# Reordering small attention and RWKV score matmuls across row groups and banks, with a wider left pad on the activation tiles and new pacing constants

A Trainium2 kernel in Tile, reviewed for correctness before it was run.

## The reference

~~~python
import jax, jax.numpy as jnp
from jax import lax
import numpy as np
D_MODEL = 1024
BATCH = 1
SEQ = 1024
DEPTH = 2
CHUNK = 64
EPS = 1e-6
HEAD_DV = 64
RWKV_WIDTH = D_MODEL // 2
RWKV_HEADS = RWKV_WIDTH // HEAD_DV
RWKV_N = HEAD_DV
RWKV_DECAY_LORA = 64
RWKV_AAA_LORA = 64
RWKV_MV_LORA = 32
RWKV_GATE_LORA = 128
RWKV_GN_EPS = 64e-5
GLA_WIDTH = D_MODEL // 4
GLA_HEADS = GLA_WIDTH // HEAD_DV
GLA_DK = HEAD_DV // 2
GLA_GATE_LORA = 16
GLA_GATE_TAU = 16.0
RET_WIDTH = D_MODEL - RWKV_WIDTH - GLA_WIDTH
RET_HEADS = RET_WIDTH // HEAD_DV
RET_DK = HEAD_DV // 2
ROPE_BASE = 10000.0
MIX_WIDTH = RWKV_WIDTH + GLA_WIDTH + RET_WIDTH
IN_SIZES = (RWKV_WIDTH, RWKV_WIDTH, RWKV_WIDTH,
            GLA_HEADS * GLA_DK, GLA_HEADS * GLA_DK, GLA_WIDTH, GLA_WIDTH,
            RET_HEADS * RET_DK, RET_HEADS * RET_DK, RET_WIDTH, RET_WIDTH)
D_IN = sum(IN_SIZES)
D_FF = -(-8 * D_MODEL // (3 * 256)) * 256
kernel_name = 'hymba_rwkv7_gla_retnet_adaln_trunk'
def _token_shift(x):
    return jnp.pad(x, ((0, 0), (1, 0), (0, 0)))[:, :-1, :]
def _rmsnorm(x, g):
    x32 = x.astype(jnp.float32)
    y = x32 * lax.rsqrt(jnp.mean(x32 * x32, axis=-1, keepdims=True) + EPS)
    return (y * g.astype(jnp.float32)).astype(x.dtype)
def _head_layernorm(y, eps):
    mu = jnp.mean(y, axis=-1, keepdims=True)
    yc = y - mu
    return yc * lax.rsqrt(jnp.mean(yc * yc, axis=-1, keepdims=True) + eps)
def _rope_tables(seq):
    half = RET_DK // 2
    inv_freq = ROPE_BASE ** (-jnp.arange(half, dtype=jnp.float32) / half)
    ang = jnp.arange(seq, dtype=jnp.float32)[:, None] * inv_freq[None, :]
    return jnp.cos(ang), jnp.sin(ang)
def _rope(x, cos, sin):
    half = x.shape[-1] // 2
    x1, x2 = x[..., :half], x[..., half:]
    c, s = cos[None, :, None, :], sin[None, :, None, :]
    return jnp.concatenate([x1 * c - x2 * s, x2 * c + x1 * s], axis=-1)
def _rwkv7_mixer(h, r, k, v, v_first, mu_rkv, mu_x, w0, w1, w2, a0, a1, a2,
                 g1, g2, k_k, k_a, r_k, ln_g, ln_b, vres):
    f32 = jnp.float32
    h = h.astype(f32)
    B, S, _ = h.shape
    H, N = RWKV_HEADS, RWKV_N
    dh = _token_shift(h) - h
    xw = h + dh * mu_x[0]
    xa = h + dh * mu_x[1]
    xg = h + dh * mu_x[2]
    r = r + (_token_shift(r) - r) * mu_rkv[0]
    k = k + (_token_shift(k) - k) * mu_rkv[1]
    v = v + (_token_shift(v) - v) * mu_rkv[2]
    w = -jax.nn.softplus(-(w0 + jnp.tanh(xw @ w1) @ w2)) - 0.5
    decay = jnp.exp(-jnp.exp(w))
    a = jax.nn.sigmoid(a0 + (xa @ a1) @ a2)
    g = jax.nn.sigmoid(xg @ g1) @ g2
    kk = (k * k_k).reshape(B, S, H, N)
    kk = kk / jnp.maximum(jnp.sqrt(jnp.sum(kk * kk, axis=-1, keepdims=True)), 1e-12)
    k = k * (1.0 + (a - 1.0) * k_a)
    if vres is not None:
        mu_v, v0, v1, v2 = vres
        xv = h + dh * mu_v
        v = v + (v_first - v) * jax.nn.sigmoid(v0 + (xv @ v1) @ v2)
    def to_tm(t):
        return jnp.moveaxis(t.reshape(B, S, H, N), 1, 0)
    xs = (to_tm(r), to_tm(decay), to_tm(k), to_tm(v), jnp.moveaxis(kk, 1, 0), to_tm(a))
    def step(state, inp):
        r_t, w_t, k_t, v_t, kk_t, a_t = inp
        s_kk = jnp.einsum('bhvk,bhk->bhv', state, kk_t)
        state = (state * w_t[:, :, None, :]
                 - s_kk[..., None] * (kk_t * a_t)[:, :, None, :]
                 + v_t[..., None] * k_t[:, :, None, :])
        return state, jnp.einsum('bhvk,bhk->bhv', state, r_t)
    _, y = lax.scan(step, jnp.zeros((B, H, N, N), f32), xs)
    y = jnp.moveaxis(y, 0, 1)
    y = _head_layernorm(y, RWKV_GN_EPS).reshape(B, S, H * N) * ln_g + ln_b
    rh, kh, vh = (t.reshape(B, S, H, N) for t in (r, k, v))
    bonus = jnp.sum(rh * kh * r_k, axis=-1, keepdims=True) * vh
    return (y + bonus.reshape(B, S, H * N)) * g, v
def _gla_mixer(h, q, k, v, gate, a1, a2, ab, ln_g):
    f32 = jnp.float32
    h = h.astype(f32)
    B, S, _ = h.shape
    NC, H, DK, DV = S // CHUNK, GLA_HEADS, GLA_DK, HEAD_DV
    log_a = jax.nn.log_sigmoid((h @ a1) @ a2 + ab) / GLA_GATE_TAU
    def chunked(t, d):
        return t.reshape(B, NC, CHUNK, H, d).transpose(1, 0, 3, 2, 4)
    qc = chunked(q * DK ** -0.5, DK)
    kc = chunked(k, DK)
    vc = chunked(v, DV)
    bc = jnp.cumsum(chunked(log_a, DK), axis=3)
    b_end = bc[:, :, :, -1:, :]
    kv = jnp.einsum('nbhcd,nbhce->nbhde', kc * jnp.exp(b_end - bc), vc)
    def step(state, inp):
        kv_c, dec_c = inp
        return state * dec_c[..., None] + kv_c, state
    _, s_prev = lax.scan(step, jnp.zeros((B, H, DK, DV), f32), (kv, jnp.exp(b_end[:, :, :, 0, :])))
    inter = jnp.einsum('nbhcd,nbhde->nbhce', qc * jnp.exp(bc), s_prev)
    def intra(blk):
        q_, k_, v_, b_ = blk
        dec = jnp.exp(-jnp.abs(b_[:, :, :, None, :] - b_[:, :, None, :, :]))
        att = jnp.sum(q_[:, :, :, None, :] * k_[:, :, None, :, :] * dec, axis=-1)
        return jnp.einsum('bhnm,bhme->bhne', att, v_)
    o = inter + lax.map(intra, (qc, kc, vc, bc))
    o = o.transpose(1, 0, 3, 2, 4).reshape(B, S, H, DV)
    o = o * lax.rsqrt(jnp.mean(o * o, axis=-1, keepdims=True) + EPS) * ln_g
    return o.reshape(B, S, H * DV) * jax.nn.silu(gate)
def _retention_mixer(q, k, v, gate, cos, sin):
    f32 = jnp.float32
    B, S, _ = q.shape
    NC, H, DK, DV = S // CHUNK, RET_HEADS, RET_DK, HEAD_DV
    qh = _rope(q.reshape(B, S, H, DK), cos, sin) * DK ** -0.5
    kh = _rope(k.reshape(B, S, H, DK), cos, sin)
    log_gamma = jnp.log1p(-(2.0 ** (-5.0 - jnp.arange(H, dtype=f32))))
    pos = jnp.arange(CHUNK, dtype=f32)
    intra_dec = jnp.exp(log_gamma[:, None, None] * jnp.abs(pos[:, None] - pos[None, :]))
    k_dec = jnp.exp(log_gamma[None, :] * (CHUNK - 1.0 - pos)[:, None])
    q_dec = jnp.exp(log_gamma[None, :] * (pos + 1.0)[:, None])
    chunk_dec = jnp.exp(log_gamma * CHUNK)
    qc = qh.reshape(B, NC, CHUNK, H, DK)
    kc = kh.reshape(B, NC, CHUNK, H, DK)
    vc = v.reshape(B, NC, CHUNK, H, DV)
    scores = jnp.einsum('bnchd,bnmhd->bnhcm', qc, kc) * intra_dec
    intra = jnp.einsum('bnhcm,bnmhe->bnche', scores, vc)
    kv = jnp.einsum('bnmhd,bnmhe->nbhde', kc * k_dec[:, :, None], vc)
    def step(state, kv_c):
        return state * chunk_dec[:, None, None] + kv_c, state
    _, s_prev = lax.scan(step, jnp.zeros((B, H, DK, DV), f32), kv)
    inter = jnp.einsum('bnchd,nbhde->bnche', qc * q_dec[:, :, None], s_prev)
    o = _head_layernorm((intra + inter).reshape(B, S, H, DV), EPS)
    return o.reshape(B, S, H * DV) * jax.nn.silu(gate)
def setup_inputs(seed: int = 0) -> dict:
    key = jax.random.key(seed)
    ks = iter(jax.random.split(key, 48))
    f32 = jnp.float32
    def nrm(shape, scale):
        return jax.random.normal(next(ks), shape, f32) * scale
    def unif(shape, lo, hi):
        return jax.random.uniform(next(ks), shape, f32, lo, hi)
    L, D, RW = DEPTH, D_MODEL, RWKV_WIDTH
    return {
        'x': nrm((BATCH, SEQ, D), 1.0),
        'c': nrm((BATCH, D), 1.0),
        'ada_w': nrm((L, D, 6 * D), 0.02),
        'ada_b': nrm((L, 6 * D), 0.01),
        'norm1_g': 1.0 + nrm((L, D), 0.02),
        'norm2_g': 1.0 + nrm((L, D), 0.02),
        'w_in': nrm((L, D, D_IN), D ** -0.5),
        'w_out': nrm((L, MIX_WIDTH, D), MIX_WIDTH ** -0.5),
        'rk_mu_rkv': unif((L, 3, RW), 0.0, 1.0),
        'rk_mu_x': unif((L, 3, D), 0.0, 1.0),
        'rk_w0': unif((L, RW), -6.0, 1.0),
        'rk_w1': nrm((L, D, RWKV_DECAY_LORA), D ** -0.5),
        'rk_w2': nrm((L, RWKV_DECAY_LORA, RW), 0.1),
        'rk_a0': nrm((L, RW), 0.5),
        'rk_a1': nrm((L, D, RWKV_AAA_LORA), D ** -0.5),
        'rk_a2': nrm((L, RWKV_AAA_LORA, RW), 0.1),
        'rk_g1': nrm((L, D, RWKV_GATE_LORA), D ** -0.5),
        'rk_g2': nrm((L, RWKV_GATE_LORA, RW), RWKV_GATE_LORA ** -0.5),
        'rk_k_k': 0.85 + nrm((L, RW), 0.05),
        'rk_k_a': 1.0 + nrm((L, RW), 0.05),
        'rk_r_k': nrm((L, RWKV_HEADS, RWKV_N), 0.1),
        'rk_ln_g': 1.0 + nrm((L, RW), 0.02),
        'rk_ln_b': nrm((L, RW), 0.01),
        'rk_mu_v': unif((L - 1, D), 0.0, 1.0),
        'rk_v0': nrm((L - 1, RW), 0.5),
        'rk_v1': nrm((L - 1, D, RWKV_MV_LORA), D ** -0.5),
        'rk_v2': nrm((L - 1, RWKV_MV_LORA, RW), 0.1),
        'gla_a1': nrm((L, D, GLA_GATE_LORA), D ** -0.5),
        'gla_a2': nrm((L, GLA_GATE_LORA, GLA_HEADS * GLA_DK), GLA_GATE_LORA ** -0.5),
        'gla_ab': nrm((L, GLA_HEADS * GLA_DK), 0.1),
        'gla_ln_g': 1.0 + nrm((L, HEAD_DV), 0.02),
        'ffn_w_gate': nrm((L, D, D_FF), D ** -0.5),
        'ffn_w_up': nrm((L, D, D_FF), D ** -0.5),
        'ffn_w_down': nrm((L, D_FF, D), D_FF ** -0.5),
        'norm_f_g': 1.0 + nrm((D,), 0.02),
    }
def reference(x, c, ada_w, ada_b, norm1_g, norm2_g, w_in, w_out,
              rk_mu_rkv, rk_mu_x, rk_w0, rk_w1, rk_w2, rk_a0, rk_a1, rk_a2,
              rk_g1, rk_g2, rk_k_k, rk_k_a, rk_r_k, rk_ln_g, rk_ln_b,
              rk_mu_v, rk_v0, rk_v1, rk_v2,
              gla_a1, gla_a2, gla_ab, gla_ln_g,
              ffn_w_gate, ffn_w_up, ffn_w_down, norm_f_g):
    f32 = jnp.float32
    S = x.shape[1]
    cos, sin = _rope_tables(S)
    splits = np.cumsum(IN_SIZES)[:-1].tolist()
    cond = jax.nn.silu(c)
    v_first = None
    for l in range(DEPTH):
        mod = (cond @ ada_w[l] + ada_b[l])[:, None, :]
        sh1, sc1, gt1, sh2, sc2, gt2 = jnp.split(mod, 6, axis=-1)
        h = _rmsnorm(x, norm1_g[l]) * (1.0 + sc1) + sh1
        (rw_r, rw_k, rw_v, gl_q, gl_k, gl_v, gl_g,
         rt_q, rt_k, rt_v, rt_g) = jnp.split((h @ w_in[l]).astype(f32), splits, axis=-1)
        vres = None if l == 0 else (rk_mu_v[l - 1], rk_v0[l - 1], rk_v1[l - 1], rk_v2[l - 1])
        y_a, v_l = _rwkv7_mixer(h, rw_r, rw_k, rw_v, v_first, rk_mu_rkv[l], rk_mu_x[l],
                                rk_w0[l], rk_w1[l], rk_w2[l], rk_a0[l], rk_a1[l], rk_a2[l],
                                rk_g1[l], rk_g2[l], rk_k_k[l], rk_k_a[l], rk_r_k[l],
                                rk_ln_g[l], rk_ln_b[l], vres)
        if l == 0:
            v_first = v_l
        y_b = _gla_mixer(h, gl_q, gl_k, gl_v, gl_g, gla_a1[l], gla_a2[l], gla_ab[l], gla_ln_g[l])
        y_c = _retention_mixer(rt_q, rt_k, rt_v, rt_g, cos, sin)
        y = jnp.concatenate([y_a, y_b, y_c], axis=-1).astype(x.dtype) @ w_out[l]
        x = x + gt1 * y
        h = _rmsnorm(x, norm2_g[l]) * (1.0 + sc2) + sh2
        x = x + gt2 * ((jax.nn.silu(h @ ffn_w_gate[l]) * (h @ ffn_w_up[l])) @ ffn_w_down[l])
    return _rmsnorm(x, norm_f_g)
_drawn_inputs = setup_inputs
def setup_inputs(seed=0):
    import zlib
    import numpy as np
    out = dict(_drawn_inputs(seed))
    spreads = {}
    factors = {'ada_b': 2.888,
     'norm1_g': 4.291,
     'norm2_g': 4.946,
     'rk_w1': 2.946,
     'rk_w2': 3.057,
     'rk_k_k': 12.945,
     'rk_ln_g': 49.965,
     'rk_ln_b': 64.0,
     'rk_mu_v': 3.925,
     'gla_ab': 6.963,
     'gla_ln_g': 8.0,
     'norm_f_g': 8.02}
    for name, (base, spread) in spreads.items():
        noise = np.random.default_rng([zlib.crc32(name.encode()), seed]).standard_normal(out[name].shape)
        drawn = base * np.exp(spread * noise) if base else spread * noise
        out[name] = __import__('jax').numpy.asarray(drawn.astype(out[name].dtype))
    for name, factor in factors.items():
        out[name] = (out[name] * factor).astype(out[name].dtype)
    return out
~~~

## The kernel before

This version passed the check below.

Parts that the change does not touch are left out, as marked.

~~~python
import itertools
from contextlib import ExitStack, nullcontext
import numpy as np
import concourse.bass as bass
import concourse.tile as tile
from concourse import mybir
from concourse._compat import with_exitstack
F32 = mybir.dt.float32
F32R = mybir.dt.float32r
I32 = mybir.dt.int32
AF = mybir.ActivationFunctionType
ALU = mybir.AluOpType
PSUM = bass.MemoryType.PSUM
DRAM = bass.MemoryType.DRAM
L = 2
D = 1024
S = 1024
KT = 8
RW = 512
CH = 64
FF = 2816
FT = FF // 128
KAPPA = float(np.exp(-0.5))
EPS = 1e-6
GN_EPS = 64e-5
RATE0 = 1.8
RATE1 = 0.8
VY = 2.0
FZ = 2.0
POSTZ = 3.0
YP = 0.0
LQ = 3
POSTY = 2.0
FY = 4.0
RATE2 = 0.8
RATEH = 0.8
YT = 9.0
XV = 2
PR1 = 4.0
PR2 = 3.0
PR3 = 0.8
PR4 = 0.5
PR5 = 1.0
PR6 = 3.2
PR7 = 0.5
PR8 = 1.0
PR9 = 1.0
CH1 = 1.0
CH2 = 1.0
CH3 = 1.5
AT1 = 0.8
AT2 = 1.0
AT3 = 0.7
AT4 = 0.25
AT5 = 1.0
GL1 = 1.0
GL2 = 2.0
GL3 = 1.5
GL4 = 1.0
NP = 1.0
WRB = 3
WHB = 3
WLB = 3
XPB = 11
AHEAD = 60
RATEP = 1.5
RATEN = 1.0
_PC = {}
_n = 0
for _name, _w in (("ada_b", 48), ("n1g", 8), ("n2g", 8), ("mux", 24), ("muv", 8), ("mur", 12),
                  ("w0", 4), ("a0", 4), ("kk", 4), ("ka", 4), ("rk", 4), ("lng", 4), ("lnb", 4),
                  ("v0", 4), ("gab", 1), ("glg", 1), ("nfg", 8)):
    _PC[_name] = (_n, _n + _w)
    _n += _w
NPV = _n
_CC = {}
# ... lines 77 to 82 left out
NCST = _n
@with_exitstack
def trunk_kernel(ctx, tc, xT, cT, ada_w, pv, wfm, wo, wg, wu, wd, l1w, l2a, l2g, l2c,
# ... lines 86 to 88 left out
    V, A, G, T, SY = nc.vector, nc.scalar, nc.gpsimd, nc.tensor, nc.sync
    WQ, AQ, TQ = nc.sync, nc.sync, nc.scalar
    WS = nc.gpsimd
    ec = ctx.enter_context
    const = ec(tc.tile_pool(name="const", bufs=1))
    par = ec(tc.tile_pool(name="par", bufs=1))
    dram = ec(tc.tile_pool(name="dram", bufs=1, space=DRAM))
    hp = ec(tc.tile_pool(name="hp", bufs=16))
    wp = ec(tc.tile_pool(name="wp", bufs=2))
    psd = ec(tc.tile_pool(name="psd", bufs=2, space=PSUM))
    pss = ec(tc.tile_pool(name="pss", bufs=1, space=PSUM))
    cs_t = const.tile([128, NCST], F32, name="cs_t")
    gm_t = const.tile([128, 6, 64], I32, name="gm_t")
    om = const.tile([128, 128], F32, name="om")
    G.memset(om, 1.0 / D)
    eps = const.tile([128, 1], F32, name="eps")
    G.memset(eps, EPS)
    lnt = const.tile([128, 1], F32, name="lnt")
# ... lines 107 to 114 left out
    HV = [slice(0, 512), slice(512, 1024)]
# ... lines 116 to 120 left out
    def behind(gen, rate):
        streams.append([gen, rate, 0.0])
    def advance(st):
        with tc.issue_after(mark[0]) if mark else nullcontext():
            cost = next(st[0], None)
        if cost is None:
            streams.remove(st)
            return False
        st[2] -= cost
        return True
    def pump(n=1):
        for st in list(streams):
# ... lines 133 to 146 left out
    def w_tile(name="wr"):
        return wp.tile([128, 1024], F32, tag="wr", name=name, bufs=WRB)
# ... lines 149 to 152 left out
    def split_w(wr, n=1024, pool=wp, bufs=(WHB, WLB), ahead=AHEAD, E=A):
        wh = pool.tile([128, 1024], F32R, tag="wh", name="wh", bufs=bufs[0])
        wl = pool.tile([128, 1024], F32R, tag="wl", name="wl", bufs=bufs[1])
        with tc.high_priority(offset=ahead) if ahead else nullcontext():
            (E.copy if E is A else E.tensor_copy)(wh[:, :n], wr[:, :n])
            WS.tensor_tensor(out=wl[:, :n], in0=wr[:, :n], in1=f32(wh[:, :n]), op=ALU.subtract)
        return wh, wl
    def get_w(src, n=1024):
        return split_w(load_w(src, n), n)
    def split(src, hi, lo, E=V):
        A.copy(hi, src)
        E.tensor_tensor(out=lo, in0=src, in1=f32(hi), op=ALU.subtract)
    def bank():
        return psd.tile([128, 512], F32, tag="psd", name="psd")
    def dense(w, act, nk=KT, M=128, order=None):
# ... lines 168 to 170 left out
        for k in order:
            sh, sl = wh[:, k * 128:k * 128 + M], wl[:, k * 128:k * 128 + M]
            T.matmul(ps[:M], sh, act(k, 0), start=(k == order[0]), stop=False)
            T.matmul(ps[:M], sh, act(k, 1), start=False, stop=False)
            mark[:] = [T.matmul(ps[:M], sl, act(k, 0), start=False, stop=(k == order[-1])).ins]
            pump(0.65)
        return ps
    def bank4(name):
        return pss.tile([128, 512], F32, tag=name, name=name, bufs=2 if name == "pm" else 1)
    pvt, pvh, mod = [], [], []
    for l in range(L):
        pvt.append(par.tile([128, NPV], F32, name=f"pv{l}"))
        pvh.append(par.tile([128, NPV], F32, name=f"pvh{l}"))
        mod.append(par.tile([128, 6, 8], F32, name=f"mod{l}"))
# ... lines 185 to 190 left out
    cb = par.tile([128, D], F32, name="cb")
# ... lines 192 to 196 left out
    def ada_tile(l, rnd, k, pool=None, single=False):
        w = pool.tile([128, 1024], F32, tag="aw", name="aw", bufs=9) if pool else w_tile("aw")
# ... lines 199 to 201 left out
        if single or k == KT - 1:
            ks = slice(k if single else 0, k + 1)
            V.tensor_tensor(out=mod[l][:, rnd, ks], in0=mod[l][:, rnd, ks],
                            in1=P(l, "ada_b")[:, rnd * 8:(rnd + 1) * 8][:, ks], op=ALU.add)
# ... lines 206 to 208 left out
        for _ in range(n):
            if todo and todo[0][0] < nlayers:
                ada_tile(*todo.pop(0))
    def rstd_of(x, idle=None):
        acc = wp.tile([128, 512], F32, tag="nr", name="acc", bufs=1)
        if idle:
            ps = bank()
        for k in range(KT):
            if idle:
                sq = idle.tile([128, 512], F32, tag="sq", name="sq", bufs=5)
            else:
                sq = acc if k == 0 else wp.tile([128, 512], F32, tag="n", name="sq", bufs=2)
            A.activation(out=sq, in_=x[k], func=AF.Square)
            if idle:
                T.matmul(ps, om, sq, start=k == 0, stop=k == KT - 1)
                if k == 0:
                    A.activation(out=lnt, in_=sq[:, 0:1], func=AF.Ln, bias=eps)
            elif k:
                V.tensor_tensor(out=acc, in0=acc, in1=sq, op=ALU.add)
        yield 8.0
        if not idle:
            ps = bank()
            T.matmul(ps, om, acc, start=True, stop=True)
        A.activation(out=acc, in_=ps, func=AF.Ln, bias=eps)
        rstd_last[:] = [A.activation(out=acc, in_=acc, func=AF.Exp, scale=-0.5).ins]
        yield 1.0
        return acc
    rstd_last = []
    hlast = {}
    def norm_h(x, l, hf, which, h, pool=hp, r=None, mods=None, E=V, idle=None):
        if r is None:
            r = yield from rstd_of(x, idle)
        gs = par.tile([128, 8], F32, name="gs", tag=f"gs{which}")
        g = P(l, "n1g" if which == 0 else "n2g")
        if mods is None:
            V.scalar_tensor_tensor(out=gs, in0=mod[l][:, 3 * which + 1, :], scalar=1.0, in1=g, op0=ALU.add, op1=ALU.mult)
        if which == 0 and hf == 0:
            hlast[l] = par.tile([128, KT, 2], F32, name="hlast", tag="hlast")
        for k in range(KT):
            h.append([pool.tile([128, 514], F32R, tag="h", name="h", bufs=16) for _ in range(2)])
            sh = mod[l][:, 3 * which, k:k + 1]
            t = wp.tile([128, 512], F32, tag="n", name="nt", bufs=2)
            hi, lo = (h[k][j][:, 2:514] for j in range(2))
            if mods is not None:
                mods(k)
                V.scalar_tensor_tensor(out=gs[:, k:k + 1], in0=mod[l][:, 3 * which + 1, k:k + 1], scalar=1.0, in1=g[:, k:k + 1],
                                       op0=ALU.add, op1=ALU.mult)
            (V if k < XV else E).tensor_tensor(out=t, in0=x[k], in1=r, op=ALU.mult)
            A.activation(out=t, in_=t, func=AF.Identity, scale=gs[:, k:k + 1], bias=sh)
            split(t, hi, lo, E)
            if which == 0:
                for j in range(2):
                    if hf == 0:
                        G.memset(f32(h[k][j][:, 0:2]), 0.0)
                        G.tensor_copy(hlast[l][:, k, j:j + 1], f32(h[k][j][:, 513:514]))
                    else:
                        G.tensor_copy(h[k][j][:, 1:2], hlast[l][:, k, j:j + 1])
            yield 1.0
    def norm_now(*a, **kw):
        h = []
        for _ in norm_h(*a, h, **kw):
            pump(NP)
        return h
    def hact(h, shift=0):
        return lambda k, part: h[k][part][:, 2 - shift:514 - shift]
    xs_d = [[dram.tile([128, 512], F32, name=f"xs{k}{j}") for j in range(2)] for k in range(KT)]
    y_d = [[None if k < 4 else dram.tile([128, 512], F32, name=f"y{k}{j}") for j in range(2)] for k in range(KT)]
    yr_d = [dram.tile([4, 128, 512], F32, name=f"yr{j}") for j in range(2)]
    vf_d = [dram.tile([4, 128, 512], F32, name=f"vf{j}") for j in range(2)]
    def x_tile(l, k, hf, pool, bufs=XPB):
        t = pool.tile([128, 512], F32, tag="x", name="x", bufs=bufs)
        SY.dma_start(out=t, in_=xT[k][:, HV[hf]] if l == 0 else xs_d[k][hf])
        return t
    def keep(ip, name, t, p=None):
        if name not in ip:
            ip[name] = dram.tile([128, 512] if p is None else [4, 128, 512], F32, tag=f"ip_{name}", name=f"ip_{name}", bufs=2)
        SY.dma_start(out=ip[name] if p is None else ip[name][p], in_=t)
    def fetch(pool, ip, name, **kw):
        t = pool.tile([128, 512], F32, name=name, **kw)
# ... lines 288 to 290 left out
    def project(l, hf, h, pool, ip, early=None, first=None, side=None):
        act = hact(h)
        def ev(name="ev"):
            return pool.tile([128, 512], F32, tag="ev", name=name, bufs=3)
        l2s = pool.tile([128, 1024], F32R, name="l2s")
        l2l = pool.tile([128, 512], F32R, name="l2l")
        l2gs = pool.tile([128, 512], F32, name="l2gs")
        l2v = pool.tile([96, 512], F32R, name="l2v") if l else None
        ga2 = pool.tile([48, 128], F32, name="ga2")
        def load_l2():
            SY.dma_start(out=ga2[32:48], in_=l2c[l][32:48, 512:640])
            wr = w_tile()
            for r in R2:
                for j in range(2):
                    SY.dma_start(out=wr[r, 512 * j:512 * j + 512], in_=l2a[l][R2[j]])
            A.copy(l2s, wr)
            for j, r in enumerate(R2):
                c = slice(512 * j, 512 * j + 512)
                WS.tensor_tensor(out=l2l[r], in0=wr[r, c], in1=f32(l2s[r, c]), op=ALU.subtract)
            if l:
                wr = w_tile()
                for r in (slice(0, 32), slice(32, 64), slice(64, 96)):
                    SY.dma_start(out=wr[r, :512], in_=l2c[l][0:32, :512])
                A.copy(l2v, wr[0:96, :512])
                WS.tensor_tensor(out=l2v[64:96], in0=wr[64:96, :512], in1=f32(l2v[64:96]), op=ALU.subtract)
            SY.dma_start(out=l2gs, in_=l2g[l])
# ... lines 317 to 319 left out
        if hf == 0:
            mu1 = par.tile([128, 12], F32, name="mu1", tag="mu1")
            V.tensor_scalar(out=mu1, in0=mu, scalar1=-1.0, scalar2=1.0, op0=ALU.mult, op1=ALU.add)
            carry["mu1"] = mu1
            carry["rkv"] = par.tile([128, 12], F32, name="rkvl", tag="rkvl")
            carry["v"] = par.tile([32, 1], F32, name="vl", tag="vl")
        mu1, lastc = carry["mu1"], carry["rkv"]
        lv = pool.tile([96, 512], F32R, name="lv") if l else None
        lw = pool.tile([128, 512], F32R, name="lw")
        la = pool.tile([128, 512], F32R, name="la")
        lg = pool.tile([128, 512], F32, name="lg")
        lgc = pool.tile([48, 512], F32, name="lgc") if first else lg
# ... lines 332 to 334 left out
        def lora_c():
            wr, M = load_w(l1w[l, 2]), 48
            if l:
                M = 96
# ... lines 339 to 343 left out
            if l:
                vm = pool.tile([32, 514], F32, name="vm")
                if hf == 0:
                    G.memset(vm[:, 1:2], 0.0)
                else:
                    G.tensor_copy(vm[:, 1:2], carry["v"])
                A.copy(vm[:, 2:514], ps[64:96])
                if hf == 0:
                    G.tensor_copy(carry["v"], vm[:, 513:514])
                t = ev()
                V.tensor_tensor(out=t[0:32], in0=ps[0:32], in1=vm[:, 1:513], op=ALU.add)
                A.copy(lv[0:32], t[0:32])
                A.copy(lv[64:96], t[0:32])
                V.tensor_tensor(out=lv[32:64], in0=t[0:32], in1=f32(lv[0:32]), op=ALU.subtract)
            A.copy(lgc[32:48], ps[32:48])
        def gla_gate():
            ps = bank()
            T.matmul(ps, ga2[32:48], lgc[32:48], start=True, stop=True)
            t = ev()
            V.tensor_scalar(out=t, in0=ps, scalar1=P(l, "gab"), scalar2=None, op0=ALU.add)
# ... lines 364 to 369 left out
        def heads_tiles(loads=None):
# ... lines 371 to 381 left out
            for i in range(4):
# ... lines 383 to 387 left out
                more()
            ip["heads"] = True
        def lora_w(grp, raw=None, **kw):
            wr, wm = raw or load_w(l1w[l, grp]), w_tile("wm")
# ... lines 392 to 424 left out
        def lora_first():
            with tc.tile_pool(name="start", bufs=1, reuse_waits="tile") as sp:
# ... lines 427 to 433 left out
                for k in range(KT):
                    while len(h) <= k:
                        next(hgen)
                    for grp in range(2):
                        lora_mm(pss[grp], ws[grp][0], act, k, k == 0, False)
                        lora_mm(pss[grp], ws[grp][1], hact(h, 1), k, False, k == KT - 1)
                finish(hgen)
                for grp in range(2):
# ... lines 442 to 456 left out
        def lora2(p):
            pcol = slice(p * 128, (p + 1) * 128)
            a = slice(512 + p * 128, 512 + (p + 1) * 128)
            for name, pairs, b_ in (("w", ((l2s[:, pcol], lw), (l2l[0:64, pcol], lw[0:64])), "w0"),
                                    ("a", ((l2s[:, a], la), (l2l[64:128, pcol], la[64:128])), "a0"),
# ... lines 462 to 465 left out
                ps = bank()
                for i, (w_, a_) in enumerate(pairs):
                    T.matmul(ps, w_, a_, start=i == 0, stop=i == len(pairs) - 1)
                t = ev()
# ... lines 470 to 475 left out
            if p == 3:
                ip["units"] = True
        if first:
            lora_first()
            heads_tiles(lambda: (load_l2(), SY.dma_start(out=cs_t, in_=cst), SY.dma_start(out=gm_t, in_=gmk), params(1)))
            early()
            for p in range(4):
# ... lines 483 to 495 left out
        finish(side)
    R2 = [slice(0, 64), slice(64, 128)]
    AX = mybir.AxisListType.X
    cyc = {"pm": 0, "all": 0}
    BANKS = {"pm": ("pm", "px", "pm"), "all": ("pm", "yA", "px", "yB", "pm", "yu")}
    def pmx(of="all"):
        cyc[of] += 1
        return bank4(BANKS[of][cyc[of] % len(BANKS[of])])
    def pm():
        return pmx("pm")
    def by_token(src, ps):
        for a in range(4):
            T.transpose(ps[:, a * 128:a * 128 + 128], src[:, a * 128:a * 128 + 128], ident)
        return ps.rearrange("p (a f) -> p a f", a=4)
    def norm_tok(Y, pool, tmp, eps, centre):
        st = [pool.tile([128, 8], F32, tag=n, name=n, bufs=2) for n in ("mn", "vr")]
        if centre:
            V.tensor_reduce(out=st[0], in_=Y, op=ALU.add, axis=AX)
            V.tensor_scalar(out=st[0], in0=st[0], scalar1=-1.0 / 64, scalar2=None, op0=ALU.mult)
            V.tensor_tensor(out=Y, in0=Y, in1=st[0].unsqueeze(2).to_broadcast([128, 8, 64]), op=ALU.add)
        sq = ch(tmp("sq"))
        A.activation(out=sq, in_=Y, func=AF.Square)
        V.tensor_reduce(out=st[1], in_=sq, op=ALU.add, axis=AX)
        va, y, u = st[1], *(pool.tile([128, 8], F32, tag=n, name=n, bufs=2) for n in ("rs", "ru"))
        V.tensor_scalar(out=va, in0=va, scalar1=1.0 / 64, scalar2=eps, op0=ALU.mult, op1=ALU.add)
# ... lines 521 to 527 left out
    class Attn:
# ... lines 529 to 533 left out
        def values(self):
            ts = [fetch(self.pool, self.ip, f"{self.g}v{hp_}", tag="gt", bufs=3) for hp_ in range(2)]
            yield VY
            for t in ts:
                vt = self.pool.tile([128, 4, 128], F32, tag="gvt", name="gvt", bufs=2)
                A.copy(vt, by_token(t, pmx()))
                self.vt.append(vt)
                yield 0.5
        def t(self, tag, bufs=1):
            return self.pool.tile([128, 512], F32, tag=tag, name=tag, bufs=bufs)
        def tmp(self, name="gt"):
            return self.t("gt", 3)
        def v(self, h, c):
            return self.vt[h // 2][R2[c % 2], c // 2, 64 * (h % 2):64 * (h % 2) + 64]
        def scores(self, kd, qd, sink):
            for h in range(4):
                r = slice(32 * h, 32 * h + 32)
                ps = pmx()
                for c in range(8):
                    cc = slice(c * 64, c * 64 + 64)
                    T.matmul(ps[R2[c % 2], (c // 2) * 64:(c // 2) * 64 + 64], kd[r, cc], qd[r, cc], start=True, stop=True)
                sink(h, ps[:, :256].rearrange("p (a n) -> p a n", a=4))
                yield AT1
        def finish(self, att, qd, kd, dec, centre, scale):
            pool, hf, key = self.pool, self.hf, "S" + self.g
            kt = pool.tile([128, 4, 128], F32, tag="ge", name="gkt", bufs=1)
            A.copy(kt, by_token(kd, pmx()))
            yield AT2
            kv = [pmx(), pmx()]
            for c in range(8):
                for h in range(4):
                    T.matmul(kv[c % 2][32 * h:32 * h + 32, (c // 2) * 64:(c // 2) * 64 + 64],
                             kt[R2[c % 2], c // 2, 32 * h:32 * h + 32], self.v(h, c), start=True, stop=True)
                if c % 4 == 3:
                    yield AT3
            Sa = pool.tile([128, 9, 64], F32, tag="gb", name="Sa", bufs=1)
            if hf == 0:
                G.memset(Sa[:, 0, :], 0.0)
                carry[key] = par.tile([128, 64], F32, name=key, tag=key)
            else:
                G.tensor_copy(Sa[:, 0, :], carry[key])
            for c in range(8):
                V.scalar_tensor_tensor(out=Sa[:, c + 1, :], in0=Sa[:, c, :], scalar=dec(c),
                                       in1=kv[c % 2][:, (c // 2) * 64:(c // 2) * 64 + 64], op0=ALU.mult, op1=ALU.add)
                yield AT4
            if hf == 0:
                G.tensor_copy(carry[key], Sa[:, 8, :])
            Ys = []
            for hp_ in range(2):
                Y = self.t("gqe", 2).rearrange("p (a j e) -> p a j e", a=4, j=2)
                for j in range(2):
                    h = 2 * hp_ + j
                    r = slice(32 * h, 32 * h + 32)
                    o = pmx()
                    oc = [o[R2[c % 2], (c // 2) * 64:(c // 2) * 64 + 64] for c in range(8)]
                    for c in range(8):
                        T.matmul(oc[c], att[h][R2[c % 2], c // 2, :], self.v(h, c), start=c < 2, stop=False)
                    for c in range(8):
                        T.matmul(oc[c], qd[r, c * 64:c * 64 + 64], Sa[r, c, :], start=False, stop=c > 5)
                    yield AT5
                    A.copy(Y[:, :, j, :], o[:, :256].rearrange("p (a e) -> p a e", a=4))
                Ys.append(Y.rearrange("p a j e -> p (a j) e"))
                norm_tok(Ys[-1], pool, self.tmp, EPS, centre)
            yield FY
            for hp_ in range(2):
                ps = pmx()
                for a in range(4):
                    T.transpose(ps[:, a * 128:a * 128 + 128], Ys[hp_][:, 2 * a:2 * a + 2, :], ident)
                sg, r = fetch(self.pool, self.ip, f"s{(2 if centre else 0) + hp_}", tag="gt", bufs=3), self.tmp()
                V.scalar_tensor_tensor(out=r, in0=ps, scalar=scale, in1=sg, op0=ALU.mult, op1=ALU.mult)
                SY.dma_start(out=y_d[(6 if centre else 4) + hp_][self.hf], in_=r)
                yield FZ
    def att_tiles(at):
        return [at.pool.tile([128, 4, 64], F32, tag="gatt", name="gatt", bufs=4) for _ in range(4)]
    def gla(l, hf, ip, pool):
# ... lines 609 to 616 left out
        V.tensor_tensor_scan(out=b, data0=smask, data1=ab, initial=0.0, op0=ALU.mult, op1=ALU.add)
        att = att_tiles(at)
        yield from at.scores(k, q, lambda h, ps: A.copy(att[h], ps))
        for lev, hb in enumerate((32, 16, 8, 4, 2, 1)):
            nb = 512 // (2 * hb)
            e = at.t("ge")
# ... lines 623 to 630 left out
            V.tensor_tensor(out=ke, in0=k, in1=e, op=ALU.mult)
            yield GL1
            mk = gm_t[:, lev, :].unsqueeze(1).to_broadcast([128, 4, 64])
            yield from at.scores(ke, qe, lambda h, ps: V.copy_predicated(att[h], mk, ps))
        b3 = ch(b)
        qd, kd = at.t("gqd"), at.t("gkd")
        A.activation(out=qd, in_=b, func=AF.Exp, scale=1.0 / 16)
        V.tensor_tensor(out=ch(kd), in0=b3[:, :, 63:64].to_broadcast([128, 8, 64]), in1=b3, op=ALU.subtract)
        A.activation(out=kd, in_=kd, func=AF.Exp, scale=1.0 / 16)
        dec = pool.tile([128, 8], F32, tag="dec", name="dec", bufs=1)
        V.tensor_copy(dec, ch(qd)[:, :, 63])
        V.tensor_tensor(out=qd, in0=qd, in1=q, op=ALU.mult)
        V.tensor_tensor(out=kd, in0=kd, in1=k, op=ALU.mult)
        yield GL2
        yield from at.finish(att, qd, kd, lambda c: dec[:, c:c + 1], False, P(l, "glg", 0, pvh))
    def retention(l, hf, ip, pool):
        at = Attn(l, hf, ip, pool, "t")
# ... lines 648 to 652 left out
        for t in (q, k):
# ... lines 654 to 658 left out
            yield GL3
        att = att_tiles(at)
        yield from at.scores(k, q, lambda h, ps: V.tensor_tensor(
            out=att[h], in0=ps, in1=intra[:, h, :].unsqueeze(1).to_broadcast([128, 4, 64]), op=ALU.mult))
        qd, kd = at.t("gqd"), at.t("gkd")
        V.tensor_tensor(out=ch(qd), in0=ch(q), in1=C("qdec").unsqueeze(1).to_broadcast([128, 8, 64]), op=ALU.mult)
        V.tensor_tensor(out=ch(kd), in0=ch(k), in1=C("kdec").unsqueeze(1).to_broadcast([128, 8, 64]), op=ALU.mult)
        yield GL4
        yield from at.finish(att, qd, kd, lambda c: C("cdec"), True, 0.5)
    def rwkv(l, hf, ip, pool, B=1):
        tp, TB = "tp", 2
        side = itertools.cycle(("px", "yB"))
        ppm, ppx, cpm = (pm, pmx, pm) if B == 1 else (*2 * (lambda: bank4(next(side)),), lambda: bank4("pm"))
        if hf == 0:
            ka1 = par.tile([128, 4], F32, name="ka1", tag="ka1")
            V.tensor_scalar(out=ka1, in0=P(l, "ka"), scalar1=-1.0, scalar2=1.0, op0=ALU.mult, op1=ALU.add)
            carry["ka1"] = ka1
            carry["S"] = par.tile([128, 4, 64], F32, name="Srw", tag="Srw")
        ka1, state = carry["ka1"], carry["S"]
        def tmp(name):
            return pool.tile([128, 512], F32, tag="t", name=name, bufs=TB)
        def tpost(name):
            return pool.tile([128, 512], F32, tag=tp, name=name, bufs=3)
# ... lines 682 to 685 left out
        def fetch_u(n, q, **kw):
            t = pool.tile([128, 512], F32, name=n, **kw)
# ... lines 688 to 691 left out
        def prep(q, k1, r1, v1, wt, sa):
            if l == 0:
                SY.dma_start(out=unit(vf_d[hf], q), in_=p4(v1))
            else:
# ... lines 696 to 699 left out
                V.tensor_tensor(out=v1, in0=v1, in1=vf, op=ALU.add)
            kkn, sq = tmp("kkn"), tmp("sqk")
            V.tensor_tensor(out=p4(kkn), in0=p4(k1), in1=P(l, "kk").unsqueeze(2).to_broadcast([128, 4, 128]), op=ALU.mult)
            A.activation(out=sq, in_=kkn, func=AF.Square)
            ps = ppm()
            T.matmul(ps, bo, sq, start=True, stop=True)
            V.tensor_scalar(out=sq, in0=ps, scalar1=1e-24, scalar2=None, op0=ALU.max)
            A.activation(out=sq, in_=sq, func=AF.Ln)
            A.activation(out=sq, in_=sq, func=AF.Exp, scale=-0.5)
            V.tensor_tensor(out=kkn, in0=kkn, in1=sq, op=ALU.mult)
            V.tensor_tensor_scan(out=wt, data0=smask, data1=wt, initial=0.0, op0=ALU.mult, op1=ALU.add)
            pt = pool.tile([128, 8, 65], F32, tag="pt", name="pt", bufs=1)
# ... lines 712 to 719 left out
            W = pool.tile([128, 8, 2, 128], F32, tag="W", name="W", bufs=B)
            for j, r in enumerate(R2):
                (G if j else V).tensor_tensor(out=W[r, :, j, 0:64], in0=ch(kkn)[r], in1=pt[r, :, 0:64], op=ALU.mult)
                (G if j else V).tensor_tensor(out=W[r, :, j, 64:128], in0=ch(r1)[r], in1=pt[r, :, 1:65], op=ALU.mult)
            V.tensor_tensor(out=sa, in0=sa, in1=wt, op=ALU.mult)
            bk = pool.tile([128, 8, 2, 64], F32, tag="nl", name="bk", bufs=1)
            for j, r in enumerate(R2):
                V.scalar_tensor_tensor(out=bk[r, :, j, :], in0=ch(kkn)[r], scalar=-1.0, in1=ch(sa)[r], op0=ALU.mult, op1=ALU.mult)
                V.tensor_tensor(out=bk[r, :, 1 - j, :], in0=ch(k1)[r], in1=ch(wt)[r], op=ALU.mult)
            yield PR2
            pC = pool.tile([128, 4, 2], F32, tag="pC", name="pC", bufs=B)
            V.tensor_copy(pC.rearrange("p f e -> p (f e)"), pt[:, :, 64])
            for p in range(4):
                V.scalar_tensor_tensor(out=p4(r1)[:, p, :], in0=p4(r1)[:, p, :], scalar=P(l, "rk", p), in1=p4(k1)[:, p, :],
                                       op0=ALU.mult, op1=ALU.mult)
            GB = pool.tile([128, 8, 128], F32, tag="GB", name="GB", bufs=B)
            for a in (0, 4):
                for j, r in enumerate(R2):
                    o, ps = R2[1 - j], ppx()
                    for c in range(a, a + 4):
                        T.matmul(ps[:, (c - a) * 128:(c - a) * 128 + 128], bk[r, c].rearrange("p s t -> p (s t)"), W[r, c, j, :],
                                 start=True, stop=True)
                    p3 = ps.rearrange("p (a t) -> p a t", a=4)
                    mk = gmask.unsqueeze(1).to_broadcast([128, 4, 128])
                    V.tensor_tensor(out=GB[r, a:a + 4, :], in0=p3[r], in1=mk[r], op=ALU.mult)
                    V.tensor_tensor(out=W[o, a:a + 4, j, :], in0=p3[o], in1=mk[o], op=ALU.mult)
                    yield PR3
            gl = GB[:, :, 0:64]
            nd = dram.tile([32, 32, 32], F32, tag="nd", name="nd", bufs=3)
            xd = dram.tile([32, 32, 32], F32, tag="xd", name="xd", bufs=3)
            quads = [(8 * u, slice(64 * (u % 2) + 32 * (u // 2), 64 * (u % 2) + 32 * (u // 2) + 32),
                      slice(32 * (u // 2), 32 * (u // 2) + 32)) for u in range(4)]
            for u, rows, cols in quads:
                TQ.dma_start(out=nd[u:u + 8].rearrange("c s t -> s c t"), in_=gl[rows, :, cols])
            BK = pool.tile([128, 8, 2, 64], F32, tag="BK", name="BK", bufs=B)
            for a in (0, 4):
                ps = ppx()
                for c in range(a, a + 4):
                    T.transpose(ps[:, (c - a) * 128:(c - a) * 128 + 128], bk[:, c].rearrange("p s t -> p (s t)"), ident)
                A.copy(BK[:, a:a + 4].rearrange("p c j f -> p (c j f)"), ps)
                yield PR4
            nl = pool.tile([128, 32, 32], F32, tag="nl", name="nl", bufs=1)
            for q in range(4):
                TQ.dma_start(out=nl[32 * q:32 * q + 32], in_=nd)
            X = pool.tile([128, 8, 32], F32, tag="X", name="X", bufs=1)
            A.copy(X, xinit)
            SV = pool.tile([128, 8, 2, 64], F32, tag="SV", name="SV", bufs=B)
            vt = by_token(v1, ppx())
            for j in range(2):
                for e in range(2):
                    A.copy(SV[R2[1 - j], e::2, j, :], vt[R2[e], :, 64 * j:64 * j + 64])
            yield PR5
            ps = ppx()
            T.matmul(ps, bo, r1, start=True, stop=True)
            bon = pool.tile([128, 512], F32, tag="bon", name="bon", bufs=B)
            V.tensor_tensor(out=bon, in0=v1, in1=ps, op=ALU.mult)
            yield PR6
            tm = pool.tile([128, 8, 32], F32, tag="tm", name="tm", bufs=1)
# ... lines 778 to 788 left out
            xt = pool.tile([128, 8, 32], F32, tag="tm", name="xt", bufs=1)
            V.transpose(out=xt, in_=gl[:, :, 0:32])
            ps = ppm()
            for c in range(8):
                for a in (0, 64):
                    T.matmul(ps[a + 32:a + 64, c * 32:c * 32 + 32], gl[a:a + 32, c, 32:64], xt[a:a + 32, c, :],
                             start=True, stop=True)
            w1 = pool.tile([128, 8, 32], F32, tag="X", name="w1", bufs=1)
            for a in (0, 64):
                A.copy(w1[a + 32:a + 64], ps[a + 32:a + 64, :256].rearrange("p (c t) -> p c t", t=32))
            yield PR8
            ps = ppm()
            for c in range(8):
                for a in (0, 64):
                    T.matmul(ps[a:a + 32, c * 32:c * 32 + 32], w1[a + 32:a + 64, c, :], gl[a + 32:a + 64, c, 32:64],
                             start=True, stop=True)
            for a in (0, 64):
                V.tensor_copy(gl[a:a + 32, :, 32:64], ps[a:a + 32, :256].rearrange("p (c t) -> p c t", t=32))
            yield PR9
            return W, GB, BK, SV, pC, bon
        def chain(q, W, GB, BK, SV, pC, bon):
            first_, last = hf == 0 and q == 0, hf == 1 and q == 3
            SVe = SV.rearrange("p (f e) j v -> p f e j v", e=2)
            def v4(t):
                return t.rearrange("p (f v) -> p f v", f=4)
            for j, r in enumerate(R2):
                if first_:
                    G.memset(SVe[r, :, 0, j, :], 0.0)
                else:
                    G.tensor_copy(SVe[r, :, 0, j, :], state[r])
            heads_ = [(p, j, R2[j], slice(p * 64, p * 64 + 64)) for p in range(4) for j in range(2)]
            y = [bank4("yu"), bank4("yA")]
            def y2(e):
                for p, j, r, o in heads_:
                    T.matmul(y[j][R2[e], o], GB[r, 2 * p + e, 64:128], SVe[r, p, e, j, :], start=False, stop=p == 3)
            for e in range(2):
                z = cpm()
                for p, j, r, o in heads_:
                    T.matmul(z[r, o], W[:, 2 * p + e, j, 0:64], SVe[:, p, e, j, :], start=True, stop=True)
                zs = pool.tile([128, 256], F32, tag="zs", name="zs", bufs=1)
                V.tensor_copy(zs, z[:, :256])
                sp = pool.tile([128, 4, 64], F32, tag="sp", name="sp", bufs=1)
                pc = pC[:, :, e].unsqueeze(2).to_broadcast([128, 4, 64])
                for p, j, r, o in heads_:
                    T.matmul(y[j][R2[e], o], W[:, 2 * p + e, j, 64:128], SVe[:, p, e, j, :], start=p == 0, stop=False)
                for j, r in enumerate(R2):
                    G.tensor_tensor(out=sp[r], in0=SVe[r, :, e, j, :], in1=pc[r], op=ALU.mult)
                yield CH1
                u = cpm()
                for p, j, r, o in heads_:
                    T.matmul(u[r, o], GB[r, 2 * p + e, 0:64], zs[r, o], start=True, stop=True)
                if e:
                    y2(0)
                for j, r in enumerate(R2):
                    (V.tensor_copy if j else A.copy)(SVe[r, :, e, j, :], v4(u[r, :256]))
                yield CH2
                if not (e and last):
                    sn = cpm()
                    for p, j, r, o in heads_:
                        T.matmul(sn[r, o], BK[:, 2 * p + e, j, :], SVe[:, p, e, j, :], start=True, stop=True)
                    st = pool.tile([128, 4, 64], F32, tag="zs", name="st", bufs=1)
                    V.tensor_tensor(out=st, in0=v4(sn[:, :256]), in1=pc, op=ALU.mult)
                    if e:
                        V.tensor_tensor(out=state, in0=st, in1=sp, op=ALU.add)
                    else:
                        for j, r in enumerate(R2):
                            V.tensor_tensor(out=SVe[r, :, 1, j, :], in0=st[r], in1=sp[r], op=ALU.add)
                if e:
# ... lines 857 to 859 left out
        def post(q, y, bon):
            go = fetch_u("o", q, tag=tp, bufs=3)
            Y = tpost("Y")
# ... lines 863 to 911 left out
    KO = (4, 5, 6, 7, 0, 1, 2, 3)
    def pair_tiles(pool):
        return [pool.tile([128, 512], F32R, tag=t, name=t, bufs=8) for t in ("gh", "gl")]
    def y_load(l, hf, y, pool):
        for k in KO:
            t = wp.tile([128, 512], F32, tag="n", name="yl", bufs=2)
# ... lines 918 to 934 left out
    def ffn(l, hf, x, h, before_last=None, side=None):
# ... lines 936 to 940 left out
        def gate_up(f, gt):
            sg = gp.tile([128, 512], F32, tag="sg", name="sg", bufs=2)
# ... lines 943 to 963 left out
        for i, fs in enumerate(groups):
            gt = []
            if i == 5 and before_last:
                down(*wait, True)
                wait = None
                before_last()
            for f in fs:
                gate_up(f, gt)
                if wait:
                    down(*wait, False)
                    wait = None
            wait = (i, gt)
# ... lines 976 to 988 left out
    def pool(name, side=None):
        return tc.tile_pool(name=name, bufs=1, side=side, reuse_waits="tile")
# ... lines 991 to 1074 left out
def _consts():
# ... lines 1076 to 1093 left out
    put("intra", np.tile(intra.transpose(1, 0, 2).reshape(64, 256), (2, 1)))
# ... lines 1095 to 1112 left out
def _layout(inputs):
# ... lines 1114 to 1124 left out
    for l in range(L):
# ... lines 1126 to 1133 left out
        put(l, "glg", np.tile(f["gla_ln_g"][l], 2))
# ... lines 1135 to 1167 left out
def kernel(**inputs):
# ... lines 1169 to 1173 left out
    args = {k: nc.dram_tensor(f"in_{k}", v.shape, mybir.dt.from_np(v.dtype), kind="ExternalInput").ap()
            for k, v in lay.items()}
    o = nc.dram_tensor("out_dram", (KT, 128, S), F32, kind="ExternalOutput").ap()
# ... lines 1177 to 1182 left out
~~~

## The change

The change interleaves small-K matmuls that sit in different row groups of the PE array, so that neighbouring instructions can run side by side. The attention scores and outputs of four heads go to four PSUM banks at once, and the two partition halves of the RWKV Gram products go to two banks. The left pad of the `h` tiles grows from 2 to `HP = 16` columns, so the unshifted activations start at a 64-byte offset. One `sq` buffer is given back for the space, and the yield costs are retuned because there are now fewer, larger steps.

~~~diff
--- before.py
+++ after.py
@@ -37,9 +37,9 @@
 YT = 9.0
 XV = 2
 PR1 = 4.0
 PR2 = 3.0
-PR3 = 0.8
+PR3 = 1.6
 PR4 = 0.5
 PR5 = 1.0
 PR6 = 3.2
 PR7 = 0.5
@@ -47,22 +47,23 @@
 PR9 = 1.0
 CH1 = 1.0
 CH2 = 1.0
 CH3 = 1.5
-AT1 = 0.8
+AT1 = 1.2
 AT2 = 1.0
 AT3 = 0.7
 AT4 = 0.25
-AT5 = 1.0
-GL1 = 1.0
+AT5 = 1.5
+GL1 = 3.0
 GL2 = 2.0
 GL3 = 1.5
 GL4 = 1.0
 NP = 1.0
 WRB = 3
 WHB = 3
 WLB = 3
 XPB = 11
+HP = 16
 AHEAD = 60
 RATEP = 1.5
 RATEN = 1.0
 _PC = {}
@@ -214,9 +215,9 @@
         if idle:
             ps = bank()
         for k in range(KT):
             if idle:
-                sq = idle.tile([128, 512], F32, tag="sq", name="sq", bufs=5)
+                sq = idle.tile([128, 512], F32, tag="sq", name="sq", bufs=4)
             else:
                 sq = acc if k == 0 else wp.tile([128, 512], F32, tag="n", name="sq", bufs=2)
             A.activation(out=sq, in_=x[k], func=AF.Square)
             if idle:
@@ -244,12 +245,12 @@
             V.scalar_tensor_tensor(out=gs, in0=mod[l][:, 3 * which + 1, :], scalar=1.0, in1=g, op0=ALU.add, op1=ALU.mult)
         if which == 0 and hf == 0:
             hlast[l] = par.tile([128, KT, 2], F32, name="hlast", tag="hlast")
         for k in range(KT):
-            h.append([pool.tile([128, 514], F32R, tag="h", name="h", bufs=16) for _ in range(2)])
+            h.append([pool.tile([128, HP + 512], F32R, tag="h", name="h", bufs=16) for _ in range(2)])
             sh = mod[l][:, 3 * which, k:k + 1]
             t = wp.tile([128, 512], F32, tag="n", name="nt", bufs=2)
-            hi, lo = (h[k][j][:, 2:514] for j in range(2))
+            hi, lo = (h[k][j][:, HP:] for j in range(2))
             if mods is not None:
                 mods(k)
                 V.scalar_tensor_tensor(out=gs[:, k:k + 1], in0=mod[l][:, 3 * which + 1, k:k + 1], scalar=1.0, in1=g[:, k:k + 1],
                                        op0=ALU.add, op1=ALU.mult)
@@ -258,20 +259,20 @@
             split(t, hi, lo, E)
             if which == 0:
                 for j in range(2):
                     if hf == 0:
-                        G.memset(f32(h[k][j][:, 0:2]), 0.0)
-                        G.tensor_copy(hlast[l][:, k, j:j + 1], f32(h[k][j][:, 513:514]))
+                        G.memset(f32(h[k][j][:, HP - 2:HP]), 0.0)
+                        G.tensor_copy(hlast[l][:, k, j:j + 1], f32(h[k][j][:, HP + 511:HP + 512]))
                     else:
-                        G.tensor_copy(h[k][j][:, 1:2], hlast[l][:, k, j:j + 1])
+                        G.tensor_copy(h[k][j][:, HP - 1:HP], hlast[l][:, k, j:j + 1])
             yield 1.0
     def norm_now(*a, **kw):
         h = []
         for _ in norm_h(*a, h, **kw):
             pump(NP)
         return h
     def hact(h, shift=0):
-        return lambda k, part: h[k][part][:, 2 - shift:514 - shift]
+        return lambda k, part: h[k][part][:, HP - shift:HP + 512 - shift]
     xs_d = [[dram.tile([128, 512], F32, name=f"xs{k}{j}") for j in range(2)] for k in range(KT)]
     y_d = [[None if k < 4 else dram.tile([128, 512], F32, name=f"y{k}{j}") for j in range(2)] for k in range(KT)]
     yr_d = [dram.tile([4, 128, 512], F32, name=f"yr{j}") for j in range(2)]
     vf_d = [dram.tile([4, 128, 512], F32, name=f"vf{j}") for j in range(2)]
@@ -545,16 +546,17 @@
             return self.t("gt", 3)
         def v(self, h, c):
             return self.vt[h // 2][R2[c % 2], c // 2, 64 * (h % 2):64 * (h % 2) + 64]
         def scores(self, kd, qd, sink):
+            ps = [pmx() for _ in range(4)]
+            for c in range(8):
+                cc = slice(c * 64, c * 64 + 64)
+                for h in range(4):
+                    r = slice(32 * h, 32 * h + 32)
+                    T.matmul(ps[h][R2[c % 2], (c // 2) * 64:(c // 2) * 64 + 64], kd[r, cc], qd[r, cc], start=True, stop=True)
             for h in range(4):
-                r = slice(32 * h, 32 * h + 32)
-                ps = pmx()
-                for c in range(8):
-                    cc = slice(c * 64, c * 64 + 64)
-                    T.matmul(ps[R2[c % 2], (c // 2) * 64:(c // 2) * 64 + 64], kd[r, cc], qd[r, cc], start=True, stop=True)
-                sink(h, ps[:, :256].rearrange("p (a n) -> p a n", a=4))
-                yield AT1
+                sink(h, ps[h][:, :256].rearrange("p (a n) -> p a n", a=4))
+            yield AT1
         def finish(self, att, qd, kd, dec, centre, scale):
             pool, hf, key = self.pool, self.hf, "S" + self.g
             kt = pool.tile([128, 4, 128], F32, tag="ge", name="gkt", bufs=1)
             A.copy(kt, by_token(kd, pmx()))
@@ -577,22 +579,23 @@
                                        in1=kv[c % 2][:, (c // 2) * 64:(c // 2) * 64 + 64], op0=ALU.mult, op1=ALU.add)
                 yield AT4
             if hf == 0:
                 G.tensor_copy(carry[key], Sa[:, 8, :])
-            Ys = []
+            Ys, os_ = [], [pmx() for _ in range(4)]
+            def oc(h, c):
+                return os_[h][R2[c % 2], (c // 2) * 64:(c // 2) * 64 + 64]
+            for h in range(4):
+                for c in range(8):
+                    T.matmul(oc(h, c), att[h][R2[c % 2], c // 2, :], self.v(h, c), start=c < 2, stop=False)
+            for c in range(8):
+                for h in range(4):
+                    r = slice(32 * h, 32 * h + 32)
+                    T.matmul(oc(h, c), qd[r, c * 64:c * 64 + 64], Sa[r, c, :], start=False, stop=c > 5)
+            yield AT5
             for hp_ in range(2):
                 Y = self.t("gqe", 2).rearrange("p (a j e) -> p a j e", a=4, j=2)
                 for j in range(2):
-                    h = 2 * hp_ + j
-                    r = slice(32 * h, 32 * h + 32)
-                    o = pmx()
-                    oc = [o[R2[c % 2], (c // 2) * 64:(c // 2) * 64 + 64] for c in range(8)]
-                    for c in range(8):
-                        T.matmul(oc[c], att[h][R2[c % 2], c // 2, :], self.v(h, c), start=c < 2, stop=False)
-                    for c in range(8):
-                        T.matmul(oc[c], qd[r, c * 64:c * 64 + 64], Sa[r, c, :], start=False, stop=c > 5)
-                    yield AT5
-                    A.copy(Y[:, :, j, :], o[:, :256].rearrange("p (a e) -> p a e", a=4))
+                    A.copy(Y[:, :, j, :], os_[2 * hp_ + j][:, :256].rearrange("p (a e) -> p a e", a=4))
                 Ys.append(Y.rearrange("p a j e -> p (a j) e"))
                 norm_tok(Ys[-1], pool, self.tmp, EPS, centre)
             yield FY
             for hp_ in range(2):
@@ -733,18 +736,19 @@
                 V.scalar_tensor_tensor(out=p4(r1)[:, p, :], in0=p4(r1)[:, p, :], scalar=P(l, "rk", p), in1=p4(k1)[:, p, :],
                                        op0=ALU.mult, op1=ALU.mult)
             GB = pool.tile([128, 8, 128], F32, tag="GB", name="GB", bufs=B)
             for a in (0, 4):
+                pss_ = [ppx(), ppx()]
+                for c in range(a, a + 4):
+                    for j, r in enumerate(R2):
+                        T.matmul(pss_[j][:, (c - a) * 128:(c - a) * 128 + 128], bk[r, c].rearrange("p s t -> p (s t)"),
+                                 W[r, c, j, :], start=True, stop=True)
                 for j, r in enumerate(R2):
-                    o, ps = R2[1 - j], ppx()
-                    for c in range(a, a + 4):
-                        T.matmul(ps[:, (c - a) * 128:(c - a) * 128 + 128], bk[r, c].rearrange("p s t -> p (s t)"), W[r, c, j, :],
-                                 start=True, stop=True)
-                    p3 = ps.rearrange("p (a t) -> p a t", a=4)
+                    o, p3 = R2[1 - j], pss_[j].rearrange("p (a t) -> p a t", a=4)
                     mk = gmask.unsqueeze(1).to_broadcast([128, 4, 128])
                     V.tensor_tensor(out=GB[r, a:a + 4, :], in0=p3[r], in1=mk[r], op=ALU.mult)
                     V.tensor_tensor(out=W[o, a:a + 4, j, :], in0=p3[o], in1=mk[o], op=ALU.mult)
-                    yield PR3
+                yield PR3
             gl = GB[:, :, 0:64]
             nd = dram.tile([32, 32, 32], F32, tag="nd", name="nd", bufs=3)
             xd = dram.tile([32, 32, 32], F32, tag="xd", name="xd", bufs=3)
             quads = [(8 * u, slice(64 * (u % 2) + 32 * (u // 2), 64 * (u % 2) + 32 * (u // 2) + 32),
~~~

## The check

The check is the build for the chip, then a run in the instruction-level simulator with its race detector on. The run must end, and the outputs must be finite and agree with the reference within bounds. The ways it can end:

A. it passes
B. a data race: two accesses to the same memory (SBUF, PSUM or DRAM) that nothing orders, a PSUM bank conflict among them
C. a semaphore race: a wait that different increments can meet, or an increment or clear that is not ordered with a wait and can change what the wait sees
D. deadlock or hang: instructions wait on each other for ever, whether the build finds the cycle, the simulator stops, or the run times out
E. NaN or inf turns up in an output or on the way
F. wrong values: finite, but they differ from the reference by more than the check allows
G. a read of memory that was never written or still holds another tile's data, or an access out of bounds
H. the build refuses the kernel: no space, an operand or instruction that the hardware rules do not allow, or a check of the builder such as low-precision accumulation
I. the chip stops the program with an error

## The review, before the run

**PSUM slots.** `pss` has six slots: `pm` twice, and `px`, `yA`, `yB`, `yu` once each. The "all" cycle is `pm, yA, px, yB, pm, yu`.
- Any four consecutive draws use at most two `pm` and one of each other tag, so `ps = [pmx() for _ in range(4)]` fits at every phase of the cycle.
- First writes follow draw order, because at `c = 0` the inner loop runs h = 0..3.
- In `finish`, `kv` takes positions i and i+1 and `os_` takes i+2..i+5, which together are all six slots. `os_[3]` lands on the position of the earlier `by_token(kd, pmx())`, which `A.copy(kt, ...)` frees.
- If another stream shifts the cycle and `os_` meets a `kv` tag, `kv` is freed by the `Sa` chain, which does not need `os_`.

**Hold and wait.** Each `sink(h, ps[h]...)` depends only on bank h. Each `A.copy(Y..., os_[...])` depends only on its own head's matmuls. No bank's release needs one of its siblings. `os_` stays live over `yield AT5`, as `o` did before. `scores` now has no yield between its first write and its last sink.

**RWKV pair.** `pss_ = [ppx(), ppx()]` draws adjacent entries.
- With `B == 1` these are two distinct slots.
- With `B == 2` the `side` cycle gives `px` and `yB` in either order, while the chain keeps `yu`, `yA` and `pm`.
- The mask multiply for j reads only `pss_[j]`.
- The j = 0 result `W[o, a:a+4, 0, :]` and the j = 1 operand `W[r, c, 1, :]` share partitions but differ in the third index. Moving the matmuls ahead of both multiplies therefore changes no value.

**Row tiles and collisions.** The Trainium skill's "PSUM — Partial Sum Buffer" says that concurrent writes from different row tiles must not meet in one bank and quadrant.
- In `scores`, and in the `qd`/`Sa` loop, row group 32h always goes to bank h.
- In the Gram products, half j always goes to bank j.
- In the att-times-value loop, half `R2[c % 2]` goes to the same output half. The switch to 32-row tiles on a bank is further apart than before.

**Written bits.** `start=c < 2` opens each 64-partition half of each head's bank once. Columns for c ≥ 2 find clear bits and overwrite, and the `Sa` products then add. The four open groups lie in four banks, so no start clears another group's bits. The summation order per element is unchanged.

**Pad indices.**
- Data is `HP:`, 512 columns of a 528-wide tile.
- Shift 0 reads 16..527. Shift 1 reads 15..526.
- Column 15 comes from the memset of `HP - 2:HP` in half 0 and from `hlast` in half 1.
- The saved column is `HP + 511`, the last one.
- Columns 0..13 are never written, and no shown reader reaches them. `vm` keeps its own 514-wide layout, and its indices are its own.
- A hidden reader of `h` with the literal 2 would fail, but the shown matmul readers all go through `hact`.

**SBUF.** Sixteen `h` tiles in the pool `hp` grow by 56 bytes each, at most 896 bytes per partition there before padding. The `sq` cut from five to four buffers returns 2048 bytes, but only while the idle pool is open. In the projection, attention and FFN phases the growth must fit in existing slack, which cannot be counted from the shown code. Four `sq` buffers cannot deadlock, since matmul k needs only square k.

**Pacing.** GLA costs per level stay level: 4×0.8 + 1.0 = 4.2 before, and 1.2 + 3.0 = 4.2 now. `PR3` is 4×0.8 against 2×1.6. Output pacing drops from 4.0 to 1.5. These shift trace order only. Tile still derives the dependencies from accesses.

**Least trusted place.** The SBUF slack outside the start phase comes first. After it comes slot order if an attention stream overlaps an RWKV chain that holds `yu` and `yA`. That second hazard existed before in the same form.

Chances: A 87%, B 1%, C 0.5%, D 4%, E 0.5%, F 1.5%, G 1%, H 4%, I 0.5%.

Forecast: A.

## The result

The version passed the check. It also gave the right result on a Trainium2 chip.

## Which parts matter

Each of these was run through the same check:

- the change without its part at lines 218 to 251 (from `sq = idle.tile([128, 512], F32, tag="sq", name="sq", bufs=5)`) of the kernel before: was refused by the build ("IndexError: slice (Some(527), Some(528), None) for dimension 1 is out of range [0, 514] for [128, 514] /   line 1035, in trunk_kernel: project(0, 0, h, inp, ip, early=lambda: behind(first(ip), RATE0), first=start) /   line 480, in project: lora_first()")
- the change without its part at lines 585 to 746 (from `h = 2 * hp_ + j`) of the kernel before: passed the check

## Why

The version passes because the reordering changes issue order and bank assignment without changing which products are summed, and because the pad change moves its indices together.

**Pad of the `h` tiles.** The tile is `HP + 512` = 528 columns wide and the data is `[:, HP:]`.
- `hact` reads 16..527 unshifted and 15..526 shifted.
- Under `which == 0`, column 15 is written in both halves: by the memset of `HP - 2:HP` in half 0, and by the copy into `HP - 1:HP` in half 1.
- The saved column is `HP + 511` = 527, the last one.

One run decides how tightly these belong together. Without the part at lines 218 to 251, which holds the allocation and the `hi, lo` slice, the build refused a slice 527..528 on `[128, 514]`. A half-applied change in that direction fails loudly. The opposite slip, a wide tile with one reader left at `2 - shift`, would stay in bounds and read columns that are partly unwritten; not run.

**Four banks in `scores`.** The draws come from a six-position cycle with `pm` twice and `bufs=2` for `pm`, so four consecutive draws never need one slot twice. First writes follow draw order, since h runs 0..3 inside c = 0. Of the four banks, `sink(h, ps[h]...)` needs only bank h, so no bank waits for a sibling to drain.

**Four banks in `finish`.** `kv` and `os_` are six consecutive draws, all six slots if no other stream draws between. The cycle position of `os_[3]` is then the one of `by_token(kd, pmx())`, which `A.copy(kt, ...)` reads before the `kv` matmuls are traced. The copies out of `os_` depend on no other head's matmuls. If another stream shifts the cycle so that `os_` reuses a `kv` slot, the holder is the earlier `Sa` chain. That chain does not need `os_`.

**Accumulation.** `start=c < 2` opens each 64-partition half of each head's bank once, and later columns find clear bits. By the Trainium skill's "PSUM — Partial Sum Buffer", a start clears its whole bank over the quadrants written. The four open groups are therefore safe because they lie in four banks. Two heads in one bank with these start flags would lose sums; not run.

**Gram products.** The matmuls for j = 1 now precede the masked write `W[o, a:a + 4, 0, :]`. That write and the operand `W[r, c, 1, :]` share partitions but differ in the third index, so the operand is untouched. The two draws are adjacent and distinct in either form of `ppx`.

**The second run.** Without the part at lines 585 to 746, the check also passed. Line 581, `Ys = []`, lies outside that part by count. So the `os_` matmuls stayed, unread, and the old per-head code made `Y`. The old Gram loop was back as well. The new `os_` reads and the new Gram order are thus not needed for passing. The run kept the regrouped `scores`, so it does not test that piece alone.

**Not settled.** No run isolates `scores`, the pacing constants or the `sq` buffer count. SBUF slack in the later phases cannot be counted from the lines shown; the passing build shows that the layout fits. No timing is shown, so nothing says whether the interleaving is faster.

## On a chip

Nothing shown says that a simulator pass settles whether neighbouring matmuls from different row tiles meet in one PSUM bank and quadrant on silicon, which the Trainium skill's "PSUM — Partial Sum Buffer" reports as an error or as wrong sums. Inside each loop that the change regroups, each row group keeps its own bank or its own output half, and this version gave the right result on a Trainium2 chip. Its speed there is not shown.

## The review in hindsight

The forecast was right. The deciding steps were the count of four draws against six slots, the observation that "No bank's release needs one of its siblings", and the check that the Gram operand differs from the masked output in its third index. The pad indices were traced end to end, and the refused run without the allocation part agrees that they must move as one.

One statement was too easy. Of a possible overlap with an RWKV chain that holds `yu` and `yA`, the review says "That second hazard existed before in the same form." The form changed: each head used to draw one bank, and now four are drawn at once. Any four consecutive positions of the cycle include `yA` or `yu`, and some include both. Draining stays independent per bank and the check passed, but the larger footprint should have been counted. Whether the overlap occurs depends on lines left out.

## What to carry to other kernels

When a loop is regrouped to keep several PSUM banks live at once, count the consecutive draws against the slots at every phase of the cycle. Then check that each bank drains on its own matmuls alone. Keep groups that are open together and each begin with a start in separate banks or quadrants, since a start clears bits over the whole bank of the quadrants it writes. When a tile's padding changes, follow allocation, writers, carried column and shifted readers together: here a new read on the old width was refused by the build.
